# A change to a kernel

A Trainium2 kernel in Tile. Each change is traced through the code before it is run; then its result is given, and at the end why.

## The inputs

From the reference program:

~~~python
D_MODEL = 1024
BATCH = 1
SEQ = 512
DEPTH = 2
DEC_BATCH = 8
DEC_SEQ = 16
PAST_LEN = 1024
CHUNK = 64
GMLP_CHUNK = 128
Q_BLOCK = 128
G_A = 4
DG_A = 64
W_A = G_A * DG_A
H_B = 4
NOPE_DIM = 128
ROPE_DIM = 64
V_DIM = 128
W_B = H_B * V_DIM
Q_LORA = 384
KV_LORA = 256
ROPE_THETA = 10000.0
MLA_SCALE = (NOPE_DIM + ROPE_DIM) ** -0.5
H_C = 4
D_C = 64
W_C = H_C * D_C
SB_SCALE = D_C ** -0.5
MIX_WIDTH = W_A + W_B + W_C
W_IN_COLS = 2 * W_A + Q_LORA + KV_LORA + ROPE_DIM + 3 * W_C
D_FF = 4 * D_MODEL
ALPHA = (2 * DEPTH) ** 0.25
BETA = (8 * DEPTH) ** -0.25
EPS = 1e-5
kernel_name = 'hybrid_gmlp_mla_stickbreak_stream_step'
_drawn_inputs = setup_inputs
def setup_inputs(seed: int = 0) -> dict:
    key = jax.random.key(seed)
    ks = jax.random.split(key, 26)
    def nrm(k, shape, scale=1.0):
        return jax.random.normal(k, shape, jnp.float32) * scale
    return {
        'x_prompt': nrm(ks[0], (BATCH, SEQ, D_MODEL)),
        'x_sample': nrm(ks[1], (DEC_BATCH, DEC_SEQ, D_MODEL)),
        'cache_mla_ckv': nrm(ks[2], (DEPTH, DEC_BATCH, PAST_LEN, KV_LORA)),
        'cache_mla_krope': nrm(ks[3], (DEPTH, DEC_BATCH, PAST_LEN, ROPE_DIM)),
        'cache_sb_k': nrm(ks[4], (DEPTH, DEC_BATCH, PAST_LEN, H_C, D_C)),
        'cache_sb_v': nrm(ks[5], (DEPTH, DEC_BATCH, PAST_LEN, H_C, D_C)),
        'w_in': nrm(ks[6], (DEPTH, D_MODEL, W_IN_COLS), D_MODEL ** -0.5),
        'w_s': nrm(ks[7], (DEPTH, G_A, GMLP_CHUNK, GMLP_CHUNK), GMLP_CHUNK ** -0.5),
        'b_s': 1.0 + nrm(ks[8], (DEPTH, G_A, GMLP_CHUNK), 0.1),
        'g_cq': 1.0 + nrm(ks[9], (DEPTH, Q_LORA), 0.1),
        'g_ckv': 1.0 + nrm(ks[10], (DEPTH, KV_LORA), 0.1),
        'w_uq': nrm(ks[11], (DEPTH, Q_LORA, H_B, NOPE_DIM + ROPE_DIM), Q_LORA ** -0.5),
        'w_uk': nrm(ks[12], (DEPTH, H_B, KV_LORA, NOPE_DIM), KV_LORA ** -0.5),
        'w_uv': nrm(ks[13], (DEPTH, H_B, KV_LORA, V_DIM), KV_LORA ** -0.5),
        'g_mix': 1.0 + nrm(ks[14], (DEPTH, MIX_WIDTH), 0.1),
        'w_out': nrm(ks[15], (DEPTH, MIX_WIDTH, D_MODEL), MIX_WIDTH ** -0.5 * BETA),
        'ln1_g': 1.0 + nrm(ks[16], (DEPTH, D_MODEL), 0.1),
        'ln1_b': nrm(ks[17], (DEPTH, D_MODEL), 0.02),
        'w_up': nrm(ks[18], (DEPTH, D_MODEL, D_FF), D_MODEL ** -0.5 * BETA),
        'b_up': nrm(ks[19], (DEPTH, D_FF), 0.02),
        'w_down': nrm(ks[20], (DEPTH, D_FF, D_MODEL), D_FF ** -0.5 * BETA),
        'b_down': nrm(ks[21], (DEPTH, D_MODEL), 0.02),
        'ln2_g': 1.0 + nrm(ks[22], (DEPTH, D_MODEL), 0.1),
        'ln2_b': nrm(ks[23], (DEPTH, D_MODEL), 0.02),
    }
def setup_inputs(seed=0):
    import zlib
    import numpy as np
    out = dict(_drawn_inputs(seed))
    spreads = {}
    factors = {'b_s': 3.055, 'b_up': 7.567}
    for name, (base, spread) in spreads.items():
        noise = np.random.default_rng([zlib.crc32(name.encode()), seed]).standard_normal(out[name].shape)
        drawn = base * np.exp(spread * noise) if base else spread * noise
        out[name] = __import__('jax').numpy.asarray(drawn.astype(out[name].dtype))
    for name, factor in factors.items():
        out[name] = (out[name] * factor).astype(out[name].dtype)
    return out
~~~

## The kernel

This version passes the check below. Parts that the changes do not touch are left out, as marked.

~~~python
import math
from contextlib import ExitStack
from functools import partial
import concourse.bass as bass
import concourse.tile as tile
from concourse import mybir
from concourse._compat import with_exitstack
F32 = mybir.dt.float32
F32R = mybir.dt.float32r
BF16 = mybir.dt.bfloat16
AF = mybir.ActivationFunctionType
ALU = mybir.AluOpType
# ... lines 13 to 16 left out
D = 1024
# ... lines 18 to 22 left out
ROPE = 64
QL = 384
KL = 256
# ... lines 26 to 29 left out
SB_SCALE = 64 ** -0.5
GK0 = 2.0 * math.sqrt(2.0 / math.pi)
# ... lines 32 to 38 stand in the diff
FW = 3.0
def r32(ap):
    return ap.bitcast(F32)
class Pace:
    def __init__(self):
        self.free = dict(pe=0.0, act=0.0, dve=0.0, pool=0.0)
        self.done, self.read, self.slots = {}, {}, {}
        self.pe = self.t = 0.0
    def add(self, key, cost, out, ins):
# ... lines 48 to 59 left out
    def bank(self, tag, bufs):
        names = self.slots.get(tag, [])
        return self.read.get(names[-bufs], 0.0) if len(names) >= bufs else 0.0
# ... lines 63 to 102 left out
def weave(nc, pace, lead, fill, rate, now):
    credit, live, ready = 0.0, {"P": lead, "S": fill}, {"P": 0.0, "S": 0.0}
    while live:
        want = ["S", "P"] if credit > 0 else ["P", "S"]
        want = [k for k in want if k in live]
        able = [k for k in want if ready[k] is not None and ready[k] <= pace.free["pe"]]
        some = [k for k in want if ready[k] is not None]
        k = able[0] if able else min(some, key=lambda k: ready[k]) if some else want[0]
        p0 = pace.pe
        try:
            ready[k] = next(live[k])
        except StopIteration:
            del live[k]
# ... lines 116 to 119 left out
        credit = max(-CL, min(CL, credit + (c * rate[now["P"]] if k == "P" else -c)))
# ... lines 121 to 129 left out
):
# ... lines 131 to 136 left out
    rawp = ecx(tc.tile_pool(name="raw", bufs=1))
    wp = ecx(tc.tile_pool(name="w8", bufs=4))
    xp = ecx(tc.tile_pool(name="xy", bufs=1))
# ... lines 140 to 145 left out
        return p.tile([128, 1024], F32, tag="raw", name="raw" + by, bufs=n)
# ... lines 147 to 151 left out
    ident = r32(identr)
    xy = xp.tile([128, 5, D], F32, name="xy")
    def x_in(t):
        return x_sample.rearrange("b s d -> (b s) d") if t == 0 else x_prompt[0, (t - 1) * 128:t * 128]
    for t in range(5):
        ld.dma_start(xy[:, t], x_in(t))
    mhalf = cp.tile([128, 4, 4], F32, name="mhalf")
    dve.memset(mhalf, -0.5)
    xscr = drp.tile([128, 5, D], F32, name="xscr")
# ... lines 161 to 167 stand in the diff
        while flag not in flags:
            yield None
    def bank(tag):
        t = ps.tile([128, 512], F32, tag=tag, name=tag, bufs=BUFS[tag])
        pace.new_bank(tag, t.tensor.name, BUFS[tag])
        return t
    def at(tag, *xs):
        return max([pace.bank(tag, BUFS[tag])] + [x if isinstance(x, float) else ready(x) for x in xs])
    def pool_of(name, side=None):
        return tc.tile_pool(name=name, bufs=1, reuse_waits="tile", **({"side": side} if side else {}))
    def tr(out, in_):
        pe.transpose(out, in_, ident)
    def trr(out, in_):
        pe.transpose(out.bitcast(F32R), in_, identr)
    def sub(out, a, b, eng=None):
        (eng or dve).tensor_tensor(out, a, r32(b), ALU.subtract)
    def split(hi, lo, src, lo_eng=None):
        act.copy(hi, src)
        sub(lo, src, hi, lo_eng)
    def mm3(out, ah, al, bh, bl, start, stop):
        pe.matmul(out, ah, bh, start=start, stop=False)
        pe.matmul(out, ah, bl, start=False, stop=False)
        pe.matmul(out, al, bh, start=False, stop=stop)
    def load_w(src, a, n, wpool=None, tag="w8", bufs=4, by="P"):
# ... lines 192 to 198 stand in the diff
        return hi, lo
    def rstd_of(ss, k, n):
        t = sm.tile([128, 4], F32, tag="rs1", name="rs1")
        pool.tensor_scalar(t[:, :n], ss, k, EPS, ALU.mult, ALU.add)
# ... lines 203 to 205 left out
    def bcast(src, n, p=None, tag="gain", bufs=1):
        t = p.tile([128, n], F32, tag=tag, name=tag, bufs=bufs) if p else stage("S")[:, :n]
        ld.dma_start(t, src.partition_broadcast(128))
        return t
# ... lines 210 to 213 left out
    def mask_of(pl, i, by):
        m = pl.tile([128, 128], F32R, name="mask")
        raw = stage(by)[:, :128]
        ld.dma_start(raw, c_mask[:, i])
        act.copy(m, raw)
        return m
    junk = cp.tile([128, 512], BF16, name="junk")
    def rms_to(out, src, g, n):
        ss = sm.tile([128, 1], F32, tag="ss", name="ss")
        act.activation(junk[:, :n], src, AF.Square, accum_out=ss)
        r = rstd_of(ss, 1.0 / n, 1)
        dve.scalar_tensor_tensor(out, src, r[:, 0:1], g, ALU.mult, ALU.mult)
# ... lines 226 to 241 left out
    def rope_apply(out, src, rope, t, pl, nh):
        t1 = pl.tile([128, nh, 64], F32, tag="rp1", name="rp1")
        t2 = pl.tile([128, nh, 64], F32, tag="rp2", name="rp2")
        cc = rope[:, 0, t].unsqueeze(1).to_broadcast([128, nh, 64])
# ... lines 246 to 258 left out
        act.activation(a, a, AF.Exp, scale=-1.0)
# ... lines 260 to 268 left out
    def store_new(l, t, o):
        ld.dma_start(tok(o_ckvp, o_ckvs, l, t, "s c -> s c", "b s c -> (b s) c"), o[:, :KL])
        ld.dma_start(tok(o_krp, o_krs, l, t, "s c -> s c", "b s c -> (b s) c"), o[:, KL:KL + ROPE])
    def store_kv(l, t, i, o):
        op, os = ((o_kp, o_ks), (o_vp, o_vs))[i]
        ld.dma_start(tok(op, os, l, t, "s h d -> s (h d)", "b s h d -> (b s) (h d)"), o)
# ... lines 275 to 283 stand in the diff
        return slice(r, r + 256)
    def gm_weights(l, pl, v, tag):
        wsn = stage("P")[:, :512].rearrange("p (g c) -> p g c", g=4)
        wsT = pl.tile([128, 2, 4, 128], F32R, tag="wsT", name="wsT")
        bsc = pl.tile([128, 4], F32, tag="bsc", name="bsc")
        if v == 0:
            ld.dma_start(wsn, w_s[l].rearrange("g i j -> i g j"))
            ld.dma_start(bsc, b_s[l].rearrange("g i -> i g"))
            pool.memset(r32(wsT[64:128, :, :, 0:64]), 0.0)
# ... lines 293 to 299 left out
        pt = bank(tag)
        for g in range(4):
            tr(pt[:, g * 128:(g + 1) * 128], wsn[:, g])
        pv = pt.rearrange("p (g c) -> p g c", c=128)
# ... lines 304 to 309 left out
    def gm_group(l, t0, nt, ws, gmx, pl, tag):
        wsT, bsc = ws
        ts = slice(t0, t0 + nt)
# ... lines 313 to 346 left out
    def p_layer(l):
        tiles = (1, 2, 3, 4, 0) if l else (0, 1, 2, 3, 4)
# ... lines 349 to 358 left out
        def project(c0, n):
            units = list(units_of(c0, n, "P"))
            for t in tiles:
# ... lines 362 to 364 left out
                    accumulate(pa[:, :n], t, *u)
                yield t, pa[:, :n]
# ... lines 367 to 373 stand in the diff
                    accumulate(pas[t][:, :n], t, k0, k1, wh, wl)
                    if k1 == 8:
                        yield t, pas[t][:, :n]
        now["P"] = f"in{l}"
        xin_cm = pool_of(f"xin{l}", "left")
        xin = xin_cm.__enter__()
        XT = xin.tile([128, 2, 8, 512], F32R, name="xT")
        xS = xin.tile([128, 2, 8, 128], F32R, name="xS")
# ... lines 382 to 394 left out
        for t, pa in project(O_CQ, QL):
# ... lines 396 to 408 left out
        for t, pa in project(O_CKV, KL + ROPE):
# ... lines 410 to 417 left out
        def dense():
# ... lines 419 to 436 left out
            def gmlp():
                gmx = bcast(g_mix[l, 0:256], 256, den, "gmxa")
                act.activation(xy[:, :, 0:512], xy[:, :, 0:512], AF.Gelu_apprx_tanh)
                with tc.high_priority():
                    tc.keep_in_program_order(act.preload_act_table_set("natural_log_exp_and_others"))
                for v, groups in ((1, ((0, 1),)), (0, ((1, 2), (3, 2)))):
                    ws = yield from gm_weights(l, den, v, "acc")
                    for t0, nt in groups:
                        yield from gm_group(l, t0, nt, ws, gmx, den, "acc")
# ... lines 446 to 456 stand in the diff
        om_cm = pool_of(f"om{l}", "left")
        om = om_cm.__enter__()
        XT = om.tile([128, 2, 8, 512], F32R, name="yT")
        bup = om.tile([128, FF // 128], F32, name="bup")
        ld.dma_start(bup, b_up[l].rearrange("(f p) -> p f", p=128))
        g1, b1, bd = (bcast(x[l], D, om, "hT", 4) for x in (ln1_g, ln1_b, b_down))
        def cols(t):
            return slice((t - 1) * 128, t * 128)
# ... lines 465 to 508 left out
        ws = [wup(0), wup(1)]
# ... lines 510 to 552 left out
        om_cm.__exit__(None, None, None)
    def load_wkv(l, a, mp):
        raw = stage("P")
        for i, src in enumerate((w_uk, w_uv)):
            for k in range(2):
                ld.dma_start(raw.rearrange("p (i k h n) -> p i k h n", i=2, k=2, h=2)[:, i, k],
                             src[l, 2 * a:2 * a + 2, k * 128:(k + 1) * 128].rearrange("h p n -> p h n"))
        w = mp.tile([128, 2, 1024], F32R, tag="wkv", name="wkv")
# ... lines 561 to 571 stand in the diff
                W[a] = load_wq(l, a), load_wkv(l, a, mp)
            cT = CQ[a, tp] = mp.tile([128, 2, 3, 256], F32R, tag="cqT", name="cqT")
            cq = stage("P")[:, :2 * QL].rearrange("p (t c) -> p t c", t=2)
            ld.dma_start(cq, cqd[:, 2 * tp + 1:2 * tp + 3])
# ... lines 576 to 582 left out
        def k_tr(a, tp):
# ... lines 584 to 586 left out
            if a == 0:
                kd = mp.tile([128, 2, 2, 2, 64], F32R, tag="d2", name="kd2")
# ... lines 589 to 596 left out
            if a == 0:
                yield at("acc", kd)
                pt = bank("acc")
                for i in range(4):
                    trr(pt[:, i * 128:(i + 1) * 128], kd[:, i // 2, i % 2].rearrange("p a d -> p (a d)"))
                act.copy(krT[:, :, tp * 256:(tp + 1) * 256].rearrange("p i (t c) -> p i t c", t=2),
                         pt.rearrange("p (t i c) -> p i t c", t=2, i=2))
        def k_mm(a, tp):
            cT = CK.pop((a, tp))
# ... lines 606 to 612 stand in the diff
                c = slice(h * 128, (h + 1) * 128)
                for k in range(2):
                    mm3(pa[:, h * 256:(h + 1) * 256], w[:, 0, 0, k, c], w[:, 1, 0, k, c], cT[:, 0, k], cT[:, 1, k], k == 0, k == 1)
            c = slice(tp * 256, (tp + 1) * 256)
            split(KN[a][:, 0, :, c], KN[a][:, 1, :, c], pa.rearrange("p (h c) -> p h c", h=2))
            yield at("acc")
            pa = bank("acc")
            for i in range(2):
# ... lines 621 to 627 stand in the diff
            pa = bank("acc")
            for i in range(2):
                c = slice(i * 128, (i + 1) * 128)
                o = pa[:, i * 128:(i + 1) * 128].rearrange("p (h d) -> p h d", h=2)
                for k in range(3):
                    wh, wl = (x.rearrange("p (h d) -> p h d", h=2)[:, :, NOPE:] for x in wq[k])
                    mm3(o, cT[:, 0, k, c], cT[:, 1, k, c], wh, wl, k == 0, k == 2)
            qr = mp.tile([128, 4, 64], F32, tag="qr", name="qr")
# ... lines 636 to 638 left out
            for i in range(2):
                hs = slice(2 * i, 2 * i + 2)
                cc = rope[:, 0, t + i].unsqueeze(1).to_broadcast([128, 2, 64])
# ... lines 642 to 646 left out
            qd = QR[a, tp] = mp.tile([128, 4, 2, 64], F32R, tag="d2", name="qd1")
            split(qd[:, :, 0], qd[:, :, 1], qr)
        def q_nope(a, tp):
            cT, wq = CQ.pop((a, tp)), W[a][0]
# ... lines 651 to 656 left out
            qT = QT[a, tp] = mp.tile([128, 2, 2, 256], F32R, tag="qT", name="qT", bufs=2)
            split(qT[:, 0], qT[:, 1], pa.rearrange("p (h c) -> p h c", h=2))
        def q_x(a, tp):
            qd = QR.pop((a, tp))
            qrT = QX[a, tp] = mp.tile([128, 4, 128], F32R, tag="qrT", name="qrT", bufs=2)
            yield at("acc", qd)
            pt = bank("acc")
            for i in range(4):
                trr(pt[:, i * 128:(i + 1) * 128], qd[:, i].rearrange("p a d -> p (a d)"))
            act.copy(qrT, pt.rearrange("p (h c) -> p h c", c=128))
        def heads(qt):
            return ((0, 1),) if qt < 2 else ((0,), (1,))
        def s_st(a, qt):
# ... lines 670 to 676 stand in the diff
                s_ = bank("acc")
                n = len(hs)
                for g, h in enumerate(hs):
                    o = s_[:, g * nk:(g + 1) * nk]
                    mm3(o, qT[:, 0, h, c], qT[:, 1, h, c], knT[:, 0, h, :nk], knT[:, 1, h, :nk], True, False)
# ... lines 682 to 689 stand in the diff
                    o = slice(g * nk, (g + 1) * nk)
                    act.activation(p[:, o], s_[:, o], AF.Exp, bias=m[:, g:g + 1], scale=MLA_SCALE, accum_out=lr[:, h:h + 1])
                pp.append(p)
            dve.reciprocal(lr, lr)
            PP[a, qt] = pp, lr
        late = []
        def p_st(a, qt):
            nk = (qt + 1) * 128
            pp, r = PP.pop((a, qt))
            for j, (p, hs) in enumerate(zip(pp, heads(qt))):
                n = len(hs) * nk
                yield at("acc", p)
# ... lines 702 to 708 stand in the diff
                    yield from late.pop(0)()
        pys = {}
        def p_v(a, qt, j, hs, pT, r):
            t = qt + 1
            nk = (qt + 1) * 128
            vM = VM[a]
            yield at("acc", pT, vM)
            if j == 0:
# ... lines 717 to 730 stand in the diff
        rest = [(k_mm, 0), (q_nope, 0), (q_x, 0), (q_tr, 1), (k_tr, 1), (s_st, 0), (q_rope, 1), (s_st, 1), (k_mm, 1),
                (p_st, 0), (q_nope, 1), (q_x, 1), (p_st, 1), (s_st, 2), (s_st, 3)]
        last = [(p_st, 2), (p_st, 3)]
        order = [(f, 0, i) for f, i in first + rest]
        order += [x for f, g in zip(first, last + [None]) for x in ((f[0], 1, f[1]),) + (((g[0], 0, g[1]),) if g else ())]
        order += [(f, 1, i) for f, i in rest + last]
        for f, a, i in order:
            if f is k_mm and i == 0:
                while late:
                    yield from late.pop(0)()
            yield from f(a, i)
# ... lines 742 to 754 stand in the diff
        def prep_q(qt):
# ... lines 756 to 794 stand in the diff
            n = ng * (qt + 1)
            w = W.pop(u)
            yield at(tt, w)
# ... lines 798 to 804 stand in the diff
            wT = WT.pop(u)
            yield at(yt_ if h0 == 0 else "none", wT)
            if h0 == 0:
                pys[qt] = bank(yt_)
            py = pys[qt]
            for g in range(ng):
# ... lines 811 to 830 stand in the diff
        made = 1
        for u in range(nu + 2):
            if u < nu:
                while units[u][0] >= made:
# ... lines 835 to 837 left out
                if made < 4 and units[min(u + 2, nu - 1)][0] >= made:
                    yield from preps[made - 1]
# ... lines 840 to 851 stand in the diff
        pa = bank(tag)
        for k in range(3):
            mm3(pa[:, :384], cT[:, 0, k], cT[:, 1, k], wq[k][0], wq[k][1], k == 0, k == 2)
        pv = pa[:, :384].rearrange("p (h d) -> p h d", d=192)
        qn = pl.tile([128, 2, 128], F32, tag="qn", name="qn")
        act.copy(qn, pv[:, :, 0:128])
        rope_apply(qr, pv[:, :, 128:192], rope, 0, pl, 2)
        yield at(ttag, qn)
        pt = bank(ttag)
# ... lines 861 to 863 left out
    def s_prep(l, prep, ql):
        qlT, qrS, cnT, cnh, krN = ql
        qT0 = prep.tile([128, 2, 2, 2, 128], F32R, name="qT0")
        qr0 = prep.tile([128, 4, 64], F32, name="qr0")
        cT = prep.tile([128, 2, 3, 128], F32R, tag="kT3", name="cqT")
        ring["S"] = prep, RAW["prep"]
        rope = rope_of(prep, 0, 1)
        cq0 = prep.tile([128, QL], F32, name="cq0")
        ld.dma_start(cq0, cqd[:, 0])
        ck0 = prep.tile([128, KL + ROPE], F32, name="ck0")
        ld.dma_start(ck0, ckd[:, 0])
        yield at("sC")
        pt = bank("sC")
        for k in range(3):
# ... lines 878 to 884 stand in the diff
        rv = raw.rearrange("p (k h n) -> p k h n", k=2, h=4)
        for k in range(2):
            ld.dma_start(rv[:, k], w_uk[l].rearrange("h (k p) n -> p k h n", p=128)[:, k])
        for g in range(2):
            yield at("sC")
            pt = bank("sC")
            for i in range(4):
                h, k = 2 * g + i // 2, i % 2
                tr(pt[:, i * 128:(i + 1) * 128], rv[:, k, h])
# ... lines 894 to 900 stand in the diff
            for h in range(4):
                trr(pt[:, h * 128:(h + 1) * 128], qd[:, i, h].rearrange("p a d -> p (a d)"))
            act.copy(qrS[:, :, i], pt.rearrange("p (h b q) -> p b h q", h=4, b=NB))
        for ct in range(2):
            yield at("sC", wuT, qT0)
            pa = bank("sC")
            c = slice(ct * 128, (ct + 1) * 128)
            for h in range(4):
                mm3(pa[:, h * 128:(h + 1) * 128], wuT[:, 0, h, c], wuT[:, 1, h, c], qT0[:, h // 2, 0, h % 2],
# ... lines 910 to 922 stand in the diff
        act.copy(krN, pt[:, :128])
    def cache_T(pl, rv):
        c4 = pl.tile([128, 2, 2, 256], F32R, tag="cT", name="cT", bufs=2)
        pt = bank("sC")
        for ct in range(2):
            for i in range(2):
                tr(pt[:, (2 * ct + i) * 128:(2 * ct + i + 1) * 128], rv[:, i, ct * 128:(ct + 1) * 128])
        pv = pt.rearrange("p (a c) -> p a c", a=2)
# ... lines 931 to 933 left out
        return pl.tile([128, 512], F32, tag="raw" + which, name="raw" + which, bufs=n)
# ... lines 935 to 942 left out
    def weights_T(pl, p):
        pTs = pl.tile([128, 9, 2, 2, 64], F32R, tag="pTs", name="pTs")
        for c0 in range(0, 9, 4):
# ... lines 946 to 948 left out
            for i in range(n):
                tr(pt[:, i * 128:(i + 1) * 128], p[:, (c0 + i) * 128:(c0 + i + 1) * 128])
            split(pTs[:, c0:c0 + n, :, 0], pTs[:, c0:c0 + n, :, 1],
                  pt[:, :n * 128].rearrange("p (i j c) -> p i j c", j=2, c=64))
# ... lines 953 to 958 stand in the diff
                pe.matmul(o, q[ct], c4[:, 0, ct], start=(ct == 0), stop=False)
                pe.matmul(o, q[ct], c4[:, 1, ct], start=False, stop=(ct == 1 and kr is None))
            if kr is not None:
                pe.matmul(o, q[2], kr[:, 256 * hf:256 * hf + 256], start=False, stop=True)
            if hf:
                fold_to(s2[64 * j:64 * j + 64, 512 * c:512 * c + 512], s_, 512, pl)
        def fresh(j, q, s_):
# ... lines 966 to 971 left out
        for j in range(2):
            q = q_of(j)
            for c in range(2):
                kr = None
                if kr_of:
                    turned = kr_of(j, c)
                s_ = None
                for hf in range(2):
                    yield at("sC")
                    c4 = cache_T(pl, load_cache(pl, src(j, c)[:, 2 * hf:2 * hf + 2], "K", n))
                    if late:
                        yield at("none", late[0].args[4])
                        late.pop(0)()
# ... lines 985 to 992 stand in the diff
        yield at("none", late[0].args[4])
        late.pop()()
        dve.tensor_tensor(s2[:, 1024:], s2[:, 1024:], msk, ALU.add)
    def sample_values(pl, pTs, src, new, done, n):
        o = pl.tile([128, 256], F32, tag="o", name="o")
        late = []
        def block(po, w, c, hf, v):
# ... lines 1000 to 1007 left out
        for j in range(2):
            po = None
            w = [pTs[:, kt, j].rearrange("p a c -> p (a c)") for kt in range(9)]
            for c in range(2):
                for hf in range(2):
                    rv = load_cache(pl, src(j, c)[:, 2 * hf:2 * hf + 2], "V", n)
                    v = pl.tile([128, 2, 2, 256], F32R, tag="cN", name="cN", bufs=2)
                    dve.tensor_copy(v[:, 0], rv)
                    sub(v[:, 1], rv, v[:, 0], pool)
                    while late:
# ... lines 1018 to 1025 stand in the diff
            yield ready(late[0].args[-1])
            late.pop(0)()
# ... lines 1028 to 1035 left out
    def lane_smla(l, ql):
        qlT, qrS, cnT, cnh, krN = ql
# ... lines 1038 to 1045 left out
        def front(pr):
            s2 = st[pr] = smp.tile([128, 1152], F32, tag="s2", name="s2", bufs=2)
            def kr_of(j, c):
                krs = smp.tile([128, 4, ROPE], F32, tag="krs", name="krs")
                ld.dma_start(krs, cache_mla_krope[l, 2 * pr + j, 512 * c:512 * c + 512].rearrange("(p k) d -> p k d", k=4))
                kd = smp.tile([128, 4, 2, ROPE], F32R, tag="kds", name="kds")
# ... lines 1052 to 1064 left out
        def mid(pr):
            lr = smp.tile([128, 1], F32, tag="lr", name="lr", bufs=2)
# ... lines 1067 to 1096 left out
        gmx = bcast(g_mix[l, 256:768], 512, smp, "rawV", KV["smla"][1])
        yield at("sC", ols, wuv[1])
        py = bank("sC")
# ... lines 1100 to 1106 left out
    def lane_ssb(l):
        sp_cm = pool_of(f"ssb{l}", "right")
        sp = sp_cm.__enter__()
# ... lines 1110 to 1116 left out
        pt = bank("sC")
        for k in range(2):
            tr(pt[:, k * 128:(k + 1) * 128], cs[:, k * 128:(k + 1) * 128])
        for k in range(2):
            for hf in range(2):
                p_ = slice(64 * hf, 64 * hf + 64)
# ... lines 1123 to 1128 left out
        pt = bank("sC")
# ... lines 1130 to 1147 left out
        def back(pr):
            pTs = yield from weights_T(sp, st.pop(pr))
            def done(o):
# ... lines 1151 to 1154 left out
                pv = pf[:, :256].rearrange("p (c j h q) -> p c j h q", c=2, j=2, h=4)
                for ct in range(2):
                    for hf in range(2):
                        p_ = slice(64 * hf, 64 * hf + 64)
# ... lines 1159 to 1162 left out
        pt = bank("sC")
# ... lines 1164 to 1168 left out
    def s_layer(l):
# ... lines 1170 to 1177 left out
        prep = prep_cm.__enter__()
# ... lines 1179 to 1187 left out
    def s_out_mlp(l):
# ... lines 1189 to 1193 left out
        yT = so.tile([128, 2, 8, 128], F32R, tag="xS", name="yTS")
# ... lines 1195 to 1199 left out
        for c in range(2):
            yield at("sC")
            pa = bank("sC")
            for i in range(4):
                wh, wl = load(w_out[l, y_rows(i), c * 512:(c + 1) * 512])
                yield ready(wl, yT)
                for k in (2 * i, 2 * i + 1):
                    mm3(pa, yT[:, 0, k], yT[:, 1, k], wh[:, k % 2], wl[:, k % 2], k == 0, k == 7)
            xs = xy[:, 0, c * 512:(c + 1) * 512]
            dve.scalar_tensor_tensor(xs, xs, ALPHA, pa, ALU.mult, ALU.add)
        layer_norm(xy[:, 0], bcast(ln1_g[l], D), bcast(ln1_b[l], D))
        now["S"] = f"mlp{l}"
        xT = so.tile([128, 2, 8, 128], F32R, tag="xS", name="x1TS")
        yield at("sC", pace.t)
# ... lines 1214 to 1221 stand in the diff
            for f in range(4):
                src = w_down[l, (f0 + f) * 128:(f0 + f + 1) * 128].rearrange("p (a c) -> p a c", a=1)
                wh, wl = load_w(src, 1, 1024, so, "wS", 3, "S")
                yield ready(wl, ht)
                for hf in range(2):
                    o = slice(hf * 512, (hf + 1) * 512)
                    mm3(down[hf], ht[:, 0, f], ht[:, 1, f], wh[:, 0, o], wl[:, 0, o], f0 + f == 0, f0 + f == 31)
# ... lines 1229 to 1252 left out
        for hf in range(2):
# ... lines 1254 to 1269 left out
def _constants():
    import numpy as np
    neg = np.float32(-1e30)
    ident = np.eye(128, dtype=np.float32)
# ... lines 1274 to 1283 left out
    mask = np.zeros((128, 2, 128), np.float32)
# ... lines 1285 to 1287 left out
    same = x[None, :] // QS == 6 + p[:, None] // 64
# ... lines 1289 to 1292 left out
def kernel(**inputs):
# ... lines 1294 to 1302 left out
    for name, a in given.items():
        arrays[f"in_{name}_dram"] = a
        args.append(nc.dram_tensor(f"in_{name}_dram", a.shape, _mybir.dt.from_np(a.dtype), kind="ExternalInput").ap())
    for i, shape in enumerate(_OUTS):
        args.append(nc.dram_tensor(f"out_{i}_dram", shape, F32, kind="ExternalOutput").ap())
# ... lines 1308 to 1311 left out
~~~

## The check

Each version is built for the chip and then run in the instruction-level simulator with its race detector on. The run must end, and the outputs must be finite and agree with the reference within bounds. A version can fail by a data race, a semaphore race, a deadlock, NaN or inf, wrong values, a read of memory that it has not written, or a refusal by the build. The simulator fills memory that was never written with NaN and refuses most reads of bytes that still belong to an earlier tile. Tile gives a tile its slot at its first write; tiles of one tag take their slots in the order in which the code first writes them, while other ready work may be reordered; a deadlock over slots is found when the kernel is built.

## Change 1, to the kernel above

~~~diff
--- before.py
+++ after.py
@@ -32,7 +32,7 @@
 GK1 = GK0 * 0.044715
 O_U, O_V, O_CQ, O_CKV, O_C = 0, 256, 512, 896, 1216
 RATE = {"in0": 0.4, "pm0": 1.0, "psb0": 1.0, "out0": 0.5, "mlp0": 0.4, "in1": 0.4, "pm1": 1.0, "psb1": 1.0, "out1": 0.5, "mlp1": 0.4}
-WM = 1.0, 0.8
+WM = 1.0, 1.2
 CL = 6.0
 KV = {"smla": (2, 2), "ssb": (3, 3)}
 RAW = {"P": 3, "den": 3, "prep": 3, "so": 4}
@@ -161,7 +161,7 @@
     cqd = drp.tile([128, 5, QL], F32, name="cqd")
     ckd = drp.tile([128, 5, KL + ROPE], F32, name="ckd")
     ccd = drp.tile([128, 5, 768], F32, name="ccd")
-    BUFS = {"none": 1, "acc": 3, "sC": 5}
+    BUFS = {"none": 1, "acc": 3, "sC": 3, "x": 2}
     now = {"P": "in0", "S": "start0"}
     flags = set()
     def wait(flag):
@@ -192,7 +192,7 @@
         raw = stage(by)
         rv = raw[:, : a * n].rearrange("p (a n) -> p a n", n=n)
         ld.dma_start(rv, src)
-        w = (wpool or wp).tile([128, 2, 1024], F32R, tag=tag, name=tag, bufs=bufs)
+        w = (wpool or wp).tile([128, 2, a * n if wpool else 1024], F32R, tag=tag, name=tag, bufs=bufs)
         hi = w[:, 0, : a * n].rearrange("p (a n) -> p a n", n=n)
         lo = w[:, 1, : a * n].rearrange("p (a n) -> p a n", n=n)
         split(hi, lo, rv)
@@ -275,9 +275,9 @@
     def latent_to(o, pa, g, rope, t, pl):
         rms_to(o[:, :KL], pa[:, :KL], g, KL)
         rope_apply(o[:, KL:KL + ROPE].unsqueeze(1), pa[:, KL:].unsqueeze(1), rope, t, pl, 1)
-    def load_wq(l, a, *where):
+    def load_wq(l, a, own=None):
         src = w_uq[l].rearrange("(k p) h d -> p k (h d)", p=128)[:, :, a * 384:(a + 1) * 384]
-        us = [load_w(src[:, s0:s1], s1 - s0, 384, *where) for s0, s1 in ((0, 2), (2, 3))]
+        us = [load_w(src[:, s0:s1], s1 - s0, 384, *((own, f"wq{s0}", 2, "S") if own else ())) for s0, s1 in ((0, 2), (2, 3))]
         return [(us[k // 2][0][:, k % 2], us[k // 2][1][:, k % 2]) for k in range(3)]
     def y_rows(i):
         r = (0, 768, 256, 512)[i]
@@ -367,7 +367,7 @@
         def stream(c0, n):
             pas = {}
             for k0, k1, wh, wl in units_of(c0, n, "S"):
-                for t, tag in zip(tiles, ("sC", "sC", "sC", "sC", "sC")):
+                for t, tag in zip(tiles, ("sC", "sC", "sC", "x", "x")):
                     yield at(tag if k0 == 0 else "none", wl), None
                     if k0 == 0:
                         pas[t] = bank(tag)
@@ -446,11 +446,15 @@
             yield from lanes(pace, (chunks(), 30.0), (gmlp(), 6.0))
             den_cm.__exit__(None, None, None)
         now["P"] = f"pm{l}"
+        sbs_cm = pool_of(f"sbs{l}", "left")
+        sbs = sbs_cm.__enter__()
+        sbg, sbm = bcast(g_mix[l, 768:1024], 256, sbs, "gmxc"), mask_of(sbs, 0, "P")
         yield from lanes(pace, (lane_pmla(l), WM[0]), (dense(), WM[1]))
-        xin_cm.__exit__(None, None, None)
         flags.add(f"mix{l}")
         now["P"] = f"psb{l}"
-        yield from lane_psb(l, "acc", "acc", "acc")
+        yield from lane_psb(l, (XT, xS, sbg, sbm), "x", "acc", "acc")
+        sbs_cm.__exit__(None, None, None)
+        xin_cm.__exit__(None, None, None)
         now["P"] = f"out{l}"
         yield from p_out_mlp(l)
     def p_out_mlp(l):
@@ -561,11 +565,13 @@
         split(w[:, 0], w[:, 1], raw)
         return w.rearrange("p e (i k c) -> p e i k c", i=2, k=2)
     def lane_pmla(l):
+        mq_cm = pool_of(f"pmlb{l}", "left")
+        mq = mq_cm.__enter__()
         mp_cm = pool_of(f"pmla{l}", "left")
         mp = mp_cm.__enter__()
         krT = mp.tile([128, 2, 512], F32R, name="krT")
         rope, mask = rope_of(mp, 1, 4), mask_of(mp, 1, "P")
-        gmx = bcast(g_mix[l, 256:768], 512, mp, "gmxb")
+        gmx = bcast(g_mix[l, 256:768], 512, mq, "gmxb")
         W, KN, VM, CQ, CK, QR, QT, QX, PP = {}, {}, {}, {}, {}, {}, {}, {}, {}
         def q_tr(a, tp):
             if tp == 0:
@@ -606,7 +612,7 @@
             w = W[a][1]
             if tp == 0:
                 KN[a] = mp.tile([128, 2, 2, 512], F32R, tag="knT", name="knT")
-                VM[a] = mp.tile([128, 2, 4, 256], F32R, tag="vM", name="vM")
+                VM[a] = mq.tile([128, 4, 2, 2, 128], F32R, tag="vM", name="vM")
             yield at("acc", cT, w)
             pa = bank("acc")
             for h in range(2):
@@ -621,7 +627,8 @@
                 c = slice(i * 128, (i + 1) * 128)
                 for k in range(2):
                     mm3(pa[:, i * 256:(i + 1) * 256], cT[:, 0, k, c], cT[:, 1, k, c], w[:, 0, 1, k], w[:, 1, 1, k], k == 0, k == 1)
-            split(VM[a][:, 0, 2 * tp:2 * tp + 2], VM[a][:, 1, 2 * tp:2 * tp + 2], pa.rearrange("p (t c) -> p t c", t=2))
+            ts = slice(2 * tp, 2 * tp + 2)
+            split(VM[a][:, ts, :, 0], VM[a][:, ts, :, 1], pa.rearrange("p (t h d) -> p t h d", t=2, h=2))
         def q_rope(a, tp):
             cT, wq = CQ[a, tp], W[a][0]
             yield at("acc", cT, wq[2][1])
@@ -670,7 +677,7 @@
             nk = (qt + 1) * 128
             qT, qrT, knT = QT[a, qt // 2], QX[a, qt // 2], KN[a]
             c = slice((qt % 2) * 128, (qt % 2) * 128 + 128)
-            lr = mp.tile([128, 2], F32, tag="lr", name="lr", bufs=3)
+            lr = mq.tile([128, 2], F32, tag="lr", name="lr", bufs=3)
             pp = []
             for hs in heads(qt):
                 yield at("acc", qT, qrT, knT)
@@ -682,8 +689,8 @@
                     for i in range(2):
                         pe.matmul(o, qrT[:, 2 * (qt % 2) + h], krT[:, i, :nk], start=False, stop=False)
                     pe.matmul(o[:, nk - 128:], identr, mask, start=False, stop=True)
-                p = mp.tile([128, 512], F32, tag="p", name="p", bufs=4)
-                m = mp.tile([128, 2], F32, tag="m", name="m", bufs=2)
+                p = mq.tile([128, 512], F32, tag="p", name="p", bufs=4)
+                m = mq.tile([128, 2], F32, tag="m", name="m", bufs=2)
                 dve.tensor_reduce(m[:, :n], s_[:, :n * nk].rearrange("p (g c) -> p g c", g=n), AX.X, ALU.max)
                 dve.tensor_scalar(m[:, :n], m[:, :n], -MLA_SCALE, None, ALU.mult)
                 for g, h in enumerate(hs):
@@ -702,7 +709,7 @@
                 pt = bank("acc")
                 for i in range(n // 128):
                     tr(pt[:, i * 128:(i + 1) * 128], p[:, i * 128:(i + 1) * 128])
-                pT = mp.tile([128, 2, 512], F32R, tag="pT", name="pT", bufs=2)
+                pT = mq.tile([128, 2, 512], F32R, tag="pT", name="pT", bufs=2)
                 split(pT[:, 0, :n], pT[:, 1, :n], pt[:, :n])
                 late.append(partial(p_v, a, qt, j, hs, pT, r))
                 if len(late) > 1:
@@ -717,14 +724,14 @@
                 pys[a] = bank("acc")
             py = pys[a]
             for g, h in enumerate(hs):
-                d = slice(h * 128, (h + 1) * 128)
                 for i in range(qt + 1):
                     b = slice(g * nk + i * 128, g * nk + (i + 1) * 128)
-                    mm3(py[:, d], pT[:, 0, b], pT[:, 1, b], vM[:, 0, i, d], vM[:, 1, i, d], i == 0, i == qt)
+                    pe.matmul(py[:, h * 256:(h + 1) * 256], pT[:, 0, b], vM[:, i, h].rearrange("p e d -> p (e d)"), start=(i == 0), stop=False)
+                    pe.matmul(py[:, h * 256:h * 256 + 128], pT[:, 1, b], vM[:, i, h, 0], start=False, stop=(i == qt))
+                yh = xy[:, t, 512 + 256 * a + 128 * h:640 + 256 * a + 128 * h]
+                act.activation(yh, py[:, h * 256 + 128:h * 256 + 256], AF.Copy, scale=r[:, h:h + 1])
+                dve.scalar_tensor_tensor(yh, py[:, h * 256:h * 256 + 128], r[:, h:h + 1], yh, ALU.mult, ALU.add)
             if hs[-1] == 1:
-                dve.tensor_tensor(xy[:, t, 512 + 256 * a:768 + 256 * a].rearrange("p (h d) -> p h d", h=2),
-                                  py[:, :256].rearrange("p (h d) -> p h d", h=2),
-                                  r.unsqueeze(2).to_broadcast([128, 2, 128]), ALU.mult)
                 if a == 1:
                     rms_to(xy[:, t, 512:1024], xy[:, t, 512:1024], gmx, 512)
         first = [(q_tr, 0), (k_tr, 0), (q_rope, 0)]
@@ -742,13 +749,20 @@
         while late:
             yield from late.pop(0)()
         mp_cm.__exit__(None, None, None)
-    def lane_psb(l, zt, tt, yt_):
+        mq_cm.__exit__(None, None, None)
+    def lane_psb(l, room, zt, tt, yt_):
+        XT, xS, gmx, mask = room
+        kT = XT[:, 0, 0:4].rearrange("p (e k) c -> p e k c", e=2)
+        qP = [XT[:, 0, i:i + 2].rearrange("p e (k f c) -> p e k f c", k=2, f=2) for i in (4, 6)]
+        for x in qP:
+            for hf in range(2):
+                pool.memset(r32(x[64 * hf:64 * hf + 64, :, :, 1 - hf]), 0.0)
+        vS = XT[:, 1, 0:4].rearrange("p q (h e d) -> p q h e d", h=4, e=2)
+        wTs = [XT[:, 1, i:i + 2] for i in (4, 6)]
         sp_cm = pool_of(f"sbp{l}", "left")
         sp = sp_cm.__enter__()
-        gmx = bcast(g_mix[l, 768:1024], 256, sp, "gmxc")
-        mask = mask_of(sp, 0, "P")
-        kS = sp.tile([128, 4, 512], F32R, name="kS")
-        vS = sp.tile([128, 2, 4, 256], F32R, name="vS")
+        ws, aa = ([sp.tile([128, 512], F32, name=f"{x}{i}") for i in range(m)] for x, m in (("w", 3), ("a", 3)))
+        wTs += [xS[:, i].rearrange("p (e k) c -> p e (k c)", e=2) for i in range(1)]
         qTs, pys = {}, {}
         units = [(0, 0, 4), (1, 0, 2), (1, 2, 2)] + [(qt, h, 1) for qt in (2, 3) for h in range(4)]
         W, WT = {}, {}
@@ -756,39 +770,30 @@
             s = slice(qt * 128, (qt + 1) * 128)
             cc = stage("P")[:, :768]
             ld.dma_start(cc, ccd[:, qt + 1])
-            kn = sp.tile([128, 4, 2, 64], F32R, tag="kn", name="kn")
-            split(kn[:, :, 0], kn[:, :, 1], cc[:, 256:512].rearrange("p (h d) -> p h d", d=64))
-            split(vS[:, 0, qt], vS[:, 1, qt], cc[:, 512:768])
-            qn = sp.tile([128, 2, 4, 2, 64], F32R, tag="qn", name="qn")
-            qv = cc[:, 0:256].rearrange("p (h d) -> p h d", d=64)
-            for i in range(2):
-                act.activation(qn[:, 0, :, i], qv, AF.Copy, scale=SB_SCALE)
-                dve.scalar_tensor_tensor(qn[:, 1, :, i], qv, SB_SCALE, r32(qn[:, 0, :, i]), ALU.mult, ALU.subtract)
-            yield at(tt, kn)
+            yield at(tt)
             pt = bank(tt)
-            for h in range(4):
-                trr(pt[:, h * 128:(h + 1) * 128], kn[:, h].rearrange("p a d -> p (a d)"))
-            act.copy(kS[:, :, s], pt.rearrange("p (h c) -> p h c", c=128))
-            qT = qTs[qt] = sp.tile([128, 2, 4, 128], F32R, tag="qT", name="qT", bufs=2)
-            for i in range(2):
-                yield at(tt, qn)
-                pt = bank(tt)
-                for h in range(4):
-                    trr(pt[:, h * 128:(h + 1) * 128], qn[:, i, h].rearrange("p a d -> p (a d)"))
-                act.copy(qT[:, i], pt.rearrange("p (h c) -> p h c", c=128))
+            for k in range(4):
+                tr(pt[:, k * 128:(k + 1) * 128], cc[:, k * 128:(k + 1) * 128])
+            pv = pt.rearrange("p (a c) -> p a c", c=128)
+            q = qTs[qt] = qP[qt % 2]
+            for hf in range(2):
+                p_ = slice(64 * hf, 64 * hf + 64)
+                act.activation(q[p_, 0, :, hf], pv[p_, 0:2], AF.Copy, scale=SB_SCALE)
+                dve.scalar_tensor_tensor(q[p_, 1, :, hf], pv[p_, 0:2], SB_SCALE, r32(q[p_, 0, :, hf]), ALU.mult, ALU.subtract)
+            split(kT[:, 0, :, s], kT[:, 1, :, s], pv[:, 2:4])
+            split(vS[:, qt, :, 0], vS[:, qt, :, 1], cc[:, 512:768].rearrange("p (h d) -> p h d", d=64), pool)
         def scores(u):
             qt, h0, ng = units[u]
             nk = (qt + 1) * 128
             qT = qTs[qt]
-            yield at(zt, qT, kS)
+            yield at(zt, qT, kT)
             z = bank(zt)
             for g in range(ng):
                 zz = z[:, g * nk:(g + 1) * nk]
-                pe.matmul(zz, qT[:, 0, h0 + g], kS[:, h0 + g, :nk], start=True, stop=False)
-                pe.matmul(zz, qT[:, 1, h0 + g], kS[:, h0 + g, :nk], start=False, stop=False)
+                k, hf = divmod(h0 + g, 2)
+                mm3(zz, qT[:, 0, k, hf], qT[:, 1, k, hf], kT[:, 0, k, :nk], kT[:, 1, k, :nk], True, False)
                 pe.matmul(zz[:, nk - 128:nk], identr, mask, start=False, stop=True)
-            w = W[u] = sp.tile([128, 512], F32, tag="w", name="w", bufs=3)
-            a = sp.tile([128, 512], F32, tag="a", name="a", bufs=2)
+            w, a = W[u], _ = ws[u % 3], aa[u % 3]
             stick_weights(w[:, :ng * nk], z[:, :ng * nk], a[:, :ng * nk], [(g * nk, nk) for g in range(ng)])
         def transposed(u):
             qt, h0, ng = units[u]
@@ -798,7 +803,7 @@
             pt = bank(tt)
             for i in range(n):
                 tr(pt[:, i * 128:(i + 1) * 128], w[:, i * 128:(i + 1) * 128])
-            wT = WT[u] = sp.tile([128, 2, 512], F32R, tag="wT", name="wT", bufs=2)
+            wT = WT[u] = wTs[u % 3]
             split(wT[:, 0, :n * 128], wT[:, 1, :n * 128], pt[:, :n * 128])
         def values(u):
             qt, h0, ng = units[u]
@@ -811,20 +816,14 @@
                 h = h0 + g
                 for i in range(qt + 1):
                     b = slice((g * (qt + 1) + i) * 128, (g * (qt + 1) + i + 1) * 128)
-                    mm3(py[0:64, h * 128:(h + 1) * 128], vS[:, 0, i, h * 64:(h + 1) * 64],
-                        vS[:, 1, i, h * 64:(h + 1) * 64], wT[:, 0, b], wT[:, 1, b], i == 0, i == qt)
+                    pe.matmul(py[:, h * 128:(h + 1) * 128], wT[:, 0, b], vS[:, i, h].rearrange("p a d -> p (a d)"), start=(i == 0), stop=False)
+                    pe.matmul(py[:, h * 128:h * 128 + 64], wT[:, 1, b], vS[:, i, h, 0], start=False, stop=(i == qt))
             if h0 + ng == 4:
-                yt = sp.tile([64, 512], F32, tag="yt", name="yt")
-                act.copy(yt, py[0:64])
-                ends.append((qt, yt))
-        ends = []
-        def end():
-            qt, yt = ends.pop(0)
-            yield at(tt, yt)
-            pt = bank(tt)
-            for h in range(4):
-                pe.transpose(pt[:, h * 64:(h + 1) * 64], yt[:, h * 128:(h + 1) * 128], ident[0:64, 0:64])
-            rms_to(xy[:, qt + 1, 256:512], pt[:, :256], gmx, 256)
+                pv = py.rearrange("p (h a d) -> p h a d", h=4, a=2)
+                yt = xy[:, qt + 1, 256:512].rearrange("p (h d) -> p h d", d=64)
+                act.copy(yt, pv[:, :, 1])
+                dve.tensor_tensor(yt, pv[:, :, 0], yt, ALU.add)
+                rms_to(xy[:, qt + 1, 256:512], xy[:, qt + 1, 256:512], gmx, 256)
         yield from prep_q(0)
         preps = [prep_q(qt) for qt in range(1, 4)]
         nu = len(units)
@@ -840,12 +839,8 @@
                     made += 1
             if 0 <= u - 1 < nu:
                 yield from transposed(u - 1)
-            if ends:
-                yield from end()
             if 0 <= u - 2 < nu:
                 yield from values(u - 2)
-        while ends:
-            yield from end()
         sp_cm.__exit__(None, None, None)
     def queries(pl, cT, wq, rope, qT, qr, tag, ttag):
         yield at(tag, cT, wq[2][1])
@@ -878,7 +873,7 @@
             tr(pt[:, k * 128:(k + 1) * 128], cq0[:, k * 128:(k + 1) * 128])
         split(cT[:, 0], cT[:, 1], pt[:, :384].rearrange("p (k c) -> p k c", c=128))
         for a in range(2):
-            wq = load_wq(l, a, prep, "wS", 2, "S")
+            wq = load_wq(l, a, prep)
             yield from queries(prep, cT, wq, rope, qT0[:, a], qr0[:, 2 * a:2 * a + 2], "sC", "sC")
         wuT = prep.tile([128, 2, 4, 256], F32R, tag="xS", name="wuT")
         raw = stage("S")
@@ -894,7 +889,7 @@
             split(wuT[:, 0, 2 * g:2 * g + 2], wuT[:, 1, 2 * g:2 * g + 2], pt.rearrange("p (h c) -> p h c", c=256))
         qd = prep.tile([128, 2, 4, 2, 64], F32R, name="qd")
         for i in range(2):
-            split(qd[:, 0, :, i], qd[:, 1, :, i], qr0)
+            split(qd[:, 0, :, i], qd[:, 1, :, i], qr0, pool)
         for i in range(2):
             yield at("sC", qd)
             pt = bank("sC")
@@ -910,13 +905,13 @@
                     qT0[:, h // 2, 1, h % 2], True, True)
             split(qlT[:, ct, :, 0], qlT[:, ct, :, 1], pa.rearrange("p (h b q) -> p b h q", h=4, b=NB))
         kd = prep.tile([128, 2, 64], F32R, name="kd")
-        split(kd[:, 0], kd[:, 1], ck0[:, KL:])
+        split(kd[:, 0], kd[:, 1], ck0[:, KL:], pool)
         yield at("sC", ck0)
         pt = bank("sC")
         for k in range(2):
             tr(pt[:, k * 128:(k + 1) * 128], ck0[:, k * 128:(k + 1) * 128])
         split(cnT[:, 0], cnT[:, 1], pt[:, :256].rearrange("p (k c) -> p k c", c=128))
-        split(cnh[:, 0], cnh[:, 1], ck0[:, :KL])
+        split(cnh[:, 0], cnh[:, 1], ck0[:, :KL], pool)
         yield at("sC", kd)
         pt = bank("sC")
         trr(pt[:, :128], kd.rearrange("p a d -> p (a d)"))
@@ -953,6 +948,7 @@
         return pTs
     def sample_scores(pl, s2, src, q_of, new, msk, n, kr_of=None, kr_new=None):
         late = []
+        acc = "sC" if kr_of else "x"
         def block(j, q, s_, hf, c4, kr, c):
             o = s_[:, 256 * hf:256 * hf + 256]
             for ct in range(2):
@@ -985,8 +981,8 @@
                     if kr_of and not hf:
                         kr = yield from turned()
                     if s_ is None:
-                        yield at("sC")
-                        s_ = bank("sC")
+                        yield at(acc)
+                        s_ = bank(acc)
                     late.append(partial(block, j, q, s_, hf, c4, kr, c))
             yield at("sC")
             fresh(j, q, bank("sC"))
@@ -1018,8 +1014,8 @@
                         yield ready(late[0].args[-1])
                         late.pop(0)()
                     if po is None:
-                        yield at("sC")
-                        po = bank("sC")
+                        yield at("x")
+                        po = bank("x")
                     late.append(partial(block, po, w, c, hf, v))
             late.append(partial(fresh, po, w, j, new))
         while late:
@@ -1214,8 +1210,8 @@
         transpose_x(xy[:, 0], xT[:, 0], xT[:, 1], "sC")
         pool.tensor_scalar(xy[:, 0], xy[:, 0], ALPHA, 0.0, ALU.mult, ALU.add)
         pool.tensor_tensor(xy[:, 0], xy[:, 0], bcast(b_down[l], D), ALU.add)
-        yield at("sC")
-        down = [bank("sC") for _ in range(2)]
+        yield at("x")
+        down = [bank("x") for _ in range(2)]
         hts = []
         def down_mm(f0):
             ht = hts.pop(0)
~~~

### Trace

1. The diff, in order.
- `WM` second weight becomes 1.2.
- `BUFS` becomes acc 3, sC 3, x 2.
- `load_w` sizes its tile at `a * n` when given a pool. `load_wq` gets tags `wq0` and `wq2`, 2 bufs each.
- `stream` uses tags sC, sC, sC, x, x.
- `p_layer` opens pool `sbs` (gain, mask) and closes `xin` only after `lane_psb`.
- `lane_pmla` splits its pool into `mq` and `mp`. `vM` becomes [128,4,2,2,128], and `p_v` forms hi/lo products in 256 columns per head.
- `lane_psb` reuses `XT` and `xS` for keys, queries, values and transposed weights. It has fixed `ws` and `aa` tiles, scores in x, and output rows directly by query.
- `s_prep` sends three subtractions to `pool`.
- `sample_scores`, `sample_values` and `down` take tag x.

2. PSUM total: 3 + 3 + 2 = 8 banks of 2 KiB, with "none" never passed to `bank`. It fits exactly.

3. `load_wq`. For s0=0, a*n = 768, so the tile is [128,2,768] = 6144 bytes, times 2. For s0=2, 384 columns give 3072 bytes, times 2. Together that is 18432 bytes against 16384 for two old `wS` slots. Returned views: k=0,1 from the first tile, k=2 from index 0 of the second. Only `:a*n` is indexed, so the smaller tile is never overrun. The pool total cannot be formed from the printed lines.

4. `stream`: does holding x banks collide with S? Five banks were held before, all of the sC tag, so an S lane needing sC was already shut out until the stream drained. Now it takes three sC (again all of that tag) and both x. The held set is the same whole, and P's own matmuls drain it. When the stream runs relative to S is in lines left out.

5. x slots between lanes. `scores` calls `bank(zt)`, all its matmuls and `stick_weights` with no yield, so z is never held over a yield. `sample_scores` for ssb pops `late` before `s_ = bank(acc)`, so one x is held. `sample_values` runs `while late` before `po = bank("x")`, again one. That leaves one x for P in smla, whose scores take sC; in ssb the two together can hold both. `down` holds both: a z emitted meanwhile waits for `down`'s reads. Do those need anything of P's? `down_mm` uses `load_w(..., so, "wS", 3, "S")`, `ht` and S's raw ring; the up products of the left-out lines had 5−2=3 sC banks before and have 3 now. Nothing printed on that path waits on z, so z is delayed, not locked.

6. smla with sC = 3. One `s_` is held, then one `pt` in `cache_T` or `turned`, then one for `fresh`. At most two banks are pending at once, below three.

7. Pool order. `sbs` opens inside `xin`; on exit `sbs` goes first, then `xin`. `mq` opens before `mp`, and `mp` exits first. `dense` exits its own pool inside the lane; its side is left out, and 1.2 changes only the pace of interleaving.

8. `vM`: `VM[a][:, ts, :, 0]` is [128,2,2,128], matching `pa` as "p t h d". In `p_v` the moving operand `vM[:, i, h]` flattens to 256 contiguous columns, hi then lo. Output h=1 occupies 256:512, one bank. First trip qt=0: start=True writes 256 columns, then pT lo times v hi adds to the first 128, whose bits are set. The products are hh+lh in the first half and hl in the second: the old three. Head 1's start clears the bank's bits but not head 0's finished data, as the Trainium skill's PSUM page says.

The second half never sees a stop flag; the same page says that flag has no observable effect on hardware.

9. Evacuation. ACT writes `yh` from the lo half scaled by `r[:, h:h+1]`, then DVE adds the hi half times r. DVE has one PSUM tensor input, the other is SBUF. Both readers and the next head's matmul touch one bank, and Tile serialises same-bank pairs. r is complete: `dve.reciprocal(lr, lr)` comes before `PP[a, qt]`. Columns 512+256a+128h cover 512:1024 over a,h. In-place rms happens only when a == 1 and the last head is done.

10. `XT` views. `kT` = XT[:,0,0:4], 4×512 as (e2,k2,c512). `qP` takes chunks 4:6 and 6:8 of plane 0, each [128,2,2,2,128]. `vS` takes plane 1 chunks 0:4, 512 = 4×2×64. `wTs` takes plane 1 chunks 4:6, 6:8 and `xS[:,0]`, 8×128 as [2,512]. No overlap. The old contents are read by projections emitted before; the tile is the same, so write-after-read is tracked.

11. Are all 128 partitions of q written? For hf=0 memset zeroes partitions 0:64 at f=1, and hf=1 zeroes 64:128 at f=0. `prep_q` writes partitions 64hf at f=hf. Head 2k+hf therefore has its data in its own half and zeros in the other. The keys transposed from `cc[:, 256:512]` place head 2k in 0:64 and 2k+1 in 64:128, which matches. `prep_q` never touches the zero parts, so they survive qt=2,3. GpSimd here touches SBUF only; the q subtraction reading PSUM is on `dve`, and the `vS` split with `pool` reads `cc`, an SBUF tile.

12. Reuse of `qP[qt % 2]`. units[3][0]=2, so prep 2 is emitted near u=1, after `scores(0)`, the only reader of q for qt=0. Prep 3 comes at u=5 (units[7]=3), after u=1,2 used the other buffer. The left-out loop lines do not upset this: prep 2 follows at earliest u=1, when u=0 is finished.

13. `w, a = W[u], _ = ws[u % 3], aa[u % 3]` assigns the same pair to both target lists, so w and W[u] agree. `W[u]` is popped one trip later and `WT[u]` two trips after its scores; three buffers suffice even apart from tracking. The six tiles have distinct names w0..a2. The printed untagged tiles are likewise told apart by name.

14. `values`: lhsT = wT block [key, query], rhs = vS [key,128], so out is [query, hi64|lo64]. Four heads make 512 columns. Last unit u=10 (qt=3,h=3): i runs 0..3, and b ends at 512. The end reads `pv[:, :, 1]` by ACT, then DVE adds `pv[:, :, 0]`, one PSUM input, then rms in place. With the ends removed, no deferred tile remains. Columns 256:512 were this lane's destination before too.

15. psb space: old sp is 8+8+2+4+8+6+4+8+2+1+0.5 = 51.5 KiB; new is 40 (xin) + 12 + 1.5 = 53.5 KiB. The pm phase grows by only 1.5 KiB.

16. `s_prep` subtractions on `pool` read `qr0` and `ck0`, both SBUF, legal; their consumers follow by tile dependence.

17. Weighing. No wrong index, unwritten byte or illegal operand was found. The riskiest new access is the full-height query operand, closed by the `pool.memset` loop over `qP`. What remains is the space left on the S side and x-slot waits against `down`. Forecast: it passes.

Verdict before the run: it passes the check (chance of passing: 79 in 100).

### Result

The version passed the check.

## Why change 1 passed

A near version deadlocked:

~~~text
DeadlockException: Deadlock detected!
Tile a_2203 (needed by I-2632, InstActivation from kernel.py::87) is waiting for a slot of tag 'a' (without tag= or offset=, a tile's tag is its name) of pool 'sbp0' (bufs=1); all of that tag's slots are held by a_2202.
Tile rawP_3733 (needed by I-3734, InstDMACopy from kernel.py::197) is waiting for a slot of tag 'raw' of pool 'raw' (bufs=3); all of that tag's slots are held by rawP_2779, rawP_3723, rawP_3728.
Tile rawV_3159 (needed by I-3160, InstDMACopy from kernel.py::934) is waiting for a slot of tag 'rawV' (without tag= or offset=, a tile's tag is its name) of pool 'smla0' (bufs=2); all of that tag's slots are held by rawV_3079, rawV_3088.
[cut]
~~~

From that version to this one (the hunks that bear on the fault; 14 others are left out):

~~~diff
--- before.py
+++ after.py
@@ -762,8 +762,6 @@
         sp_cm = pool_of(f"sbp{l}", "left")
         sp = sp_cm.__enter__()
-        ws, aa = ([r32(xS[:, e]).rearrange("p (i k) c -> p i (k c)", i=2)[:, i] for i in range(2)] for e in range(2))
-        ws += [sp.tile([128, 512], F32, name="w") for _ in range(2)]
-        aa += [sp.tile([128, 512], F32, name="a") for _ in range(2)]
-        wTs += [sp.tile([128, 2, 512], F32R, name="wT") for _ in range(1)]
+        ws, aa = ([sp.tile([128, 512], F32, name=f"{x}{i}") for i in range(m)] for x, m in (("w", 3), ("a", 3)))
+        wTs += [xS[:, i].rearrange("p (e k) c -> p e (k c)", e=2) for i in range(1)]
         qTs, pys = {}, {}
         units = [(0, 0, 4), (1, 0, 2), (1, 2, 2)] + [(qt, h, 1) for qt in (2, 3) for h in range(4)]
@@ -796,5 +794,5 @@
                 mm3(zz, qT[:, 0, k, hf], qT[:, 1, k, hf], kT[:, 0, k, :nk], kT[:, 1, k, :nk], True, False)
                 pe.matmul(zz[:, nk - 128:nk], identr, mask, start=False, stop=True)
-            w, a = W[u], _ = ws[u % 4], aa[u % 4]
+            w, a = W[u], _ = ws[u % 3], aa[u % 3]
             stick_weights(w[:, :ng * nk], z[:, :ng * nk], a[:, :ng * nk], [(g * nk, nk) for g in range(ng)])
         def transposed(u):
~~~

The easiest place to break is the set of work tiles in `lane_psb`: `w, a = W[u], _ = ws[u % 3], aa[u % 3]` returns to each tile three units later. Each tile must therefore keep its slot until the last unit that uses it.

`name=f"{x}{i}"` keeps this right. It gives w0, w1, w2, a0, a1 and a2, six tags with one slot each. The third transposed-weight buffer is a view of `xS`, which needs no new slot.

The near version wrote `aa += [sp.tile([128, 512], F32, name="a") for _ in range(2)]`, two tiles of one tag in a pool with bufs=1. With `aa[u % 4]`, the first serves units 2, 6 and 10 and the second units 3 and 7. Unit 3 needs the only slot while the first tile still has its use in unit 6 ahead.

The message states this: `a_2203` waits for tag 'a' of pool 'sbp0' (bufs=1), held by `a_2202`. It also states the rule that a tile's tag is its name when no tag= or offset= is given. `name="w"` had the same form in that version, but the printed part of the message names no wait for tag 'w'. The rawP and rawV waits are likely consequences, since the message names no link. The other differences in that comparison need no part in this cycle.

On a chip. No chip run of this version is shown, and a pass in the simulator leaves that open.

The trace in hindsight. The forecast was right. Step 13 decided it: "The six tiles have distinct names w0..a2", together with three buffers for values used one and two trips later. It did not spell out that a shared name would deadlock. The recounts hold: 8 banks, 18432 against 16384 bytes, 51.5 and 53.5 KiB, prep 2 at u=1 and prep 3 at u=5. Steps 4, 5, 7 and 12 rested partly on left-out lines: when the stream runs, the up products, the side of `dense`'s pool and the loop order. The pass settles the two doubts left in step 17, S-side space and x-slot waits against `down`, for this build.

To carry over. When tiles made once in a list replace a rotating tag and are indexed by unit modulo n, check that each has its own tag or name, or that the tag has as many slots as tiles used again later. A tile without tag= or offset= takes its name as its tag.
